# A change to a kernel

A Trainium2 kernel in raw Bass. Each change is traced through the code before it is run; then its result is given, and at the end why.

## The inputs

From the reference program:

~~~python
D_MODEL = 1024
BATCH = 1
SEQ = 256
DEPTH = 2
CHUNK = 64
MIX_WIDTH = D_MODEL
RWKV_HEADS = 8
RWKV_HEAD_DIM = 64
RWKV_WIDTH = RWKV_HEADS * RWKV_HEAD_DIM
DECAY_LORA = 64
ICL_LORA = 64
GATE_LORA = 128
RWKV_IN = 3 * RWKV_WIDTH + DECAY_LORA + ICL_LORA + GATE_LORA
RET_HEADS = 4
RET_QK_DIM = 64
RET_V_DIM = 128
RET_QK_WIDTH = RET_HEADS * RET_QK_DIM
RET_V_WIDTH = RET_HEADS * RET_V_DIM
RET_IN = 2 * RET_QK_WIDTH + 2 * RET_V_WIDTH
PROJ_WIDTH = RWKV_IN + RET_IN
D_FF = 2816
ROPE_BASE = 10000.0
NORM_EPS = 1e-6
LN_X_EPS = 64e-5
HEAD_DIM = 64
A_Q_HEADS = 8
A_KV_HEADS = 2
A_GROUP = A_Q_HEADS // A_KV_HEADS
WINDOW = 128
BLOCK = 128
ROPE_THETA = 500000.0
ROPE_DIM = HEAD_DIM // 4
A_WIDTH = A_Q_HEADS * HEAD_DIM
KV_WIDTH = A_KV_HEADS * HEAD_DIM
B_GROUPS = 8
B_GROUP_DIM = 64
B_WIDTH = B_GROUPS * B_GROUP_DIM
CHUNK_2 = 128
EVEN_IN_WIDTH = A_WIDTH + 2 * KV_WIDTH + 2 * B_WIDTH
EVEN_MIX_WIDTH = A_WIDTH + B_WIDTH
POOL_WINDOWS = (2, 4, 8, 16)
MEM_LEN = 256
def setup_inputs(seed=0):
    out = dict(first_inputs(seed))
    for name, value in second_inputs(seed + 1).items():
        if name != "x":
            out[name + "_2"] = value
    return out
def setup_inputs(seed=0):
    import zlib
    import numpy as np
    out = dict(_drawn_inputs(seed))
    spreads = {}
    factors = {'ln_x_b': 2.745,
     'l0_sinks_2': 8.0,
     'l0_sgu_ln_g_2': 2.97,
     'l0_sgu_ln_b_2': 8.0,
     'l1_ln3_b_2': 2.861}
    for name, (base, spread) in spreads.items():
        noise = np.random.default_rng([zlib.crc32(name.encode()), seed]).standard_normal(out[name].shape)
        drawn = base * np.exp(spread * noise) if base else spread * noise
        out[name] = __import__('jax').numpy.asarray(drawn.astype(out[name].dtype))
    for name, factor in factors.items():
        out[name] = (out[name] * factor).astype(out[name].dtype)
    return out
~~~

## The kernel

This version passes the check below. Parts that the changes do not touch are left out, as marked.

~~~python
from contextlib import ExitStack
import numpy as np
import concourse.bass as bass
from concourse import mybir
F32 = mybir.dt.float32
F32R = mybir.dt.float32r
BF16 = mybir.dt.bfloat16
I32 = mybir.dt.int32
ALU = mybir.AluOpType
ACT = mybir.ActivationFunctionType
AX = mybir.AxisListType
ds = bass.ds
P = 128
D = 1024
S = 256
NT = S // P
KB = D // P
DEPTH = 2
FF = 2816
# ... lines 20 to 32 left out
STEPS_FFN = FF // P
TURNS_FFN = STEPS_FFN // 2
T_IDENT, T_CUMI, T_CUMX, T_TOT, T_LMASK, T_LEV, T_ROT, T_DIST = 0, 128, 256, 384, 392, 904, 1672, 1800
# ... lines 36 to 46 left out
W0 = 448
# ... lines 48 to 51 left out
NE = 16
# ... lines 53 to 67 left out
PAIR_CHUNKS = 12
PC = PAIR_CHUNKS * NP
NSLOT = 3
UNIT_BANKS = (0, 1, 2, 3, 5, 6)
# ... lines 72 to 109 left out
    to = np.arange(S)[None, :]
# ... lines 111 to 120 left out
    r[:, R_ID:R_ID + NE] = np.arange(NE)
    r[:, R_RANK:R_RANK + NE * NE] = np.arange(NE * NE) // NE
    return t.astype(np.float32)
VEC_LAYER = 63
RSQ = 7
# ... lines 126 to 132 stand in the diff
NORMS = 3 * DEPTH + 1
MASKS = ((0, 0), (1, 0), (0, 1), (1, 1)) + tuple((lev, hf) for lev in range(2, 6) for hf in range(2))
SHIFTS = 5
LAST_TURN = 20
def both_blocks(nc, A, out):
    ctx = ExitStack()
    with ctx:
        def sb(name, shape, dt=F32):
            return ctx.enter_context(nc.sbuf_tensor(name, shape, dt))
        def sem(name):
            return ctx.enter_context(nc.semaphore(name))
        PS = ctx.enter_context(nc.psum_tensor("PS", [P, 8, 512], F32))
        tab = sb("tab", [P, T_RES])
        x = sb("x", [P, NT, D])
# ... lines 147 to 154 stand in the diff
        gain = sb("gain", [P, 2, D])
        raw = sb("raw", [P, 3, 2, 1024])
        whi = sb("whi", [P, 3, 1024], F32R)
        wlo = sb("wlo", [P, 3, 1024], F32R)
        gs = sb("gs", [P, 2, S])
        h32 = sb("h32", [P, 2, S])
        hTh = sb("hTh", [P, 2, S], F32R)
        hTl = sb("hTl", [P, 2, S], F32R)
        rws = sb("rws", [P, KB, 2, NE], F32R)
        zero = sb("zero", [P, 512], BF16)
        rs_in = sb("rs_in", [P, 16])
        rs_out = sb("rs_out", [P, 16])
        neg_half = sb("neg_half", [P, 16])
        spare16 = sb("spare16", [P, 16])
        root = sb("root", [P, NT])
        gainT = sb("gainT", [P, 3 * KB])
        gainT_all = sb("gainT_all", [P, NORMS * KB])
        bonus = sb("bonus", [P, 16])
        decC = sb("decC", [P, 16])
        proj_at = nc.sbuf_base
        proj = sb("proj", [P, NT, PROJ])
        par = sb("par", [P, 5, RW])
        RA_at = nc.sbuf_base
        RA = sb("RA", [P, 5376])
        RB_at = nc.sbuf_base
        RB = sb("RB", [P, 5888])
        gt = sb("gt", [P, NT, RW])
        tl_at = nc.sbuf_base
        tl = sb("tl", [P, 4, NT, RW])
        at = nc.alloc_sbuf_tensor_at
        memh = at("memh", [P, KB, S], F32R, offset=proj_at)
        meml = at("meml", [P, KB, S], F32R, offset=proj_at + 4 * KB * S)
        xrh = at("xrh", [P, NT, D], F32R, offset=xn_at)
        xrl = at("xrl", [P, NT, D], F32R, offset=tl_at)
        pick = at("pick", [P, NT, SLOTS], F32R, offset=gain_at)
        pickT = at("pickT", [P, NB, S], F32R, offset=RA_at + 4 * 2048)
        xgh = at("xgh", [P, KB, LARGE], F32R, offset=proj_at)
        xgl = at("xgl", [P, KB, LARGE], F32R, offset=RB_at)
        pairs_at = (proj_at + 4 * KB * LARGE, RB_at + 4 * KB * LARGE)
        xgp = [at(f"xgp{n}", [P, KB, 2 * P], F32, offset=pairs_at[n]) for n in range(2)]
# ... lines 195 to 211 left out
        ident = tab[:, T_IDENT:T_IDENT + P]
# ... lines 213 to 221 left out
        root_row = RB[:, 3072:3328]
        scaled = RB[:, 3328:4352].rearrange("p (j n) -> p j n", j=2)
# ... lines 224 to 277 left out
        iota, before, ones = (rt_tab[:, c0:c0 + P] for c0 in (R_IOTA, R_BEFORE, R_ONE))
# ... lines 279 to 313 left out
        xT_dve = sem("xT_dve")
        rw_split = sem("rw_split")
        mem_split = sem("mem_split")
        raw_in = [[sem(f"{m}_in{n}") for n in range(2)] for m in ("gate", "up", "down")]
        hi_done = [sem(f"{m}_hi") for m in ("gate", "up", "down")]
        lo_done = [sem(f"{m}_lo") for m in ("gate", "up", "down")]
        used = [sem(f"{m}_used") for m in ("gate", "up", "down")]
# ... lines 321 to 324 left out
        root_spread = sem("root_spread")
        gu_scaled = sem("gu_scaled")
        silu_ready = sem("silu_ready")
        h_ready = sem("h_ready")
        hT_ready = sem("hT_ready")
# ... lines 330 to 332 left out
        chunk_used = sem("chunk_used")
# ... lines 334 to 450 left out
        def hold(eng, signal, value):
            eng.wait_ge(signal, value)
            eng.sem_inc(paces[eng.engine], 1)
        def chain(eng, signal, start):
            def step(ins):
                step.n += 1
                ins.then_inc(signal, 1)
                eng.wait_ge(signal, start + step.n)
# ... lines 459 to 464 left out
        def _(sp):
            sp.dma_start(ident, A["tables"][:, T_IDENT:T_IDENT + P]).then_inc(start_in, 16)
# ... lines 467 to 545 left out
            for l in range(DEPTH):
# ... lines 547 to 601 left out
                def pair_load(c):
                    p, part, slot = c // PAIR_CHUNKS, c % PAIR_CHUNKS, c % NSLOT
# ... lines 604 to 610 left out
                    for e in range(2):
                        dst = ring[2 * slot + e][:]
                        if part < 8:
                            sp.dma_start(dst.rearrange("p (k f) -> p k f", k=2), half_of("e_up" if part < 4 else "e_gate", at_p[e], part % 4)).then_inc(p_in[slot], 16)
                        else:
                            sp.dma_start(dst, rows_of(at_p[e], part - 8)).then_inc(p_in[slot], 16)
# ... lines 617 to 666 left out
        def _(pool):
# ... lines 668 to 671 left out
            with pool.Fori(0, DEPTH) as l:
# ... lines 673 to 676 left out
                for t in range(NT):
                    for lev, hf in MASKS:
# ... lines 679 to 686 left out
                        nc.gpsimd.tensor_tensor(Aoff[lev % 2][:, hs], Lm[:, hs, 0:P], mask.unsqueeze(1).to_broadcast([P, 4, P]),
                                                ALU.mult).then_inc(aoff_ready, 1)
                    rsqrt(RSQ * l + 3 + t, 0, RH)
                rsqrt(RSQ * l + 5, RH, 2 * RH)
                rsqrt(RSQ * l + 6, 0, NT, root)
            rsqrt(RSQ * DEPTH, 0, NT, root)
            rsqrt(RSQ * DEPTH + 1, 0, 16)
            with pool.Fori(0, 3 * DEPTH) as k:
                for t in range(NT):
                    rsqrt(RSQ * DEPTH + 2 + 2 * k + t, t, t + 1)
        @block.scalar
        def _(act):
# ... lines 699 to 702 left out
            def turn_split(r):
                for b in range(4):
                    act.wait_ge(xT_psum, 4 * r + b + 1)
                    nc.scalar.activation(xTh[:, 2 * b:2 * b + 2, :].rearrange("p k s -> p (k s)"), PS[:, 4 + b, :], ACT.Copy).then_inc(xT_act, 1)
            def turn_scaled(r, gains, banks=range(4), at=4):
                for b in banks:
                    act.wait_ge(xT_psum, 4 * r + b + 1)
                    for i in range(2):
                        k = 2 * b + i
                        last = nc.scalar.activation(xTh[:, k, :], PS[:, at + b, i * S:(i + 1) * S], ACT.Copy, scale=gains[:, k:k + 1])
# ... lines 713 to 715 left out
                    nc.scalar.activation(xn[:, t], x[:, t], ACT.Square, scale=1.0 / 32, accum_out=rs_in[:, t:t + 1]).then_inc(sq_done, 1)
            def split(m, turn, j, slot=None, past=0):
                act.wait_ge(raw_in[m][j], 16 * (turn + past) + 16)
                if slot is None:
                    act.wait_ge(used[m], 2 * turn + j + 1)
# ... lines 721 to 748 stand in the diff
                n = 0
                def split_e():
                    nonlocal n
                    act.wait_ge(e_raw_in(n), 16 * (t_end + NC // NRAW * l + n // NRAW + 1))
                    if n < 3:
                        act.wait_ge(used[n], 2 * t_end + 1)
                    elif n < NW:
# ... lines 756 to 760 left out
                def silu_e(i):
                    act.wait_ge(e_used, NC * l + gate_end(i))
                    nc.scalar.activation(gsf[0:CAPS[i]], PS[0:CAPS[i], GB, :], ACT.Silu).then_inc(e_silu, 1)
# ... lines 764 to 774 left out
                for p in range(NP):
                    for s in range(3):
# ... lines 777 to 780 left out
                        if s == 2:
                            act.wait_ge(p_used, PC * l + PAIR_CHUNKS * p + 8)
                            nc.scalar.activation(gsp, PS[:, 7, :], ACT.Silu).then_inc(e_silu, 1)
                        if u + 1 < STEPS_D:
                            split(0, turn + j, 1 - j, past=past)
# ... lines 786 to 794 left out
                        act.wait_ge(used[1], 2 * turn + j + 1 + 1)
                        nc.scalar.activation(gs[:, j], PS[:, 4 + j, 0:S], ACT.Silu).then_inc(silu_ready, 1)
# ... lines 797 to 838 left out
            with act.Fori(0, DEPTH) as l:
# ... lines 840 to 845 left out
                def split_mix(q, width):
                    act.wait_ge(chunk_in[q % 4], 16 * (10 * l + q // 4) + 16)
                    if q == 0:
                        act.wait_ge(used[2], 2 * (t0 + TURNS_FFN))
                    if q == 2:
                        act.wait_ge(used[2], 2 * (t0 + TURNS_FFN) + 1)
                    if q > 2:
                        act.wait_ge(chunk_used, 40 * l + q + 2)
                    nc.scalar.activation(whi[:, MIX_SLOT[q % 3], 0:2 * width], raw[:, q % 4 // 2, q % 2, 0:2 * width], ACT.Copy).then_inc(chunk_hi, 1)
                def turn_out(part):
                    for i in (2 * part, 2 * part + 1):
                        b = TURN_OUT[i]
                        act.wait_ge(xT_psum, 4 * (4 * l + 2) + i + 1)
                        nc.scalar.activation(xTh[:, 2 * b:2 * b + 2, :].rearrange("p k s -> p (k s)"), PS[:, 4 + b, :], ACT.Copy).then_inc(xT_act, 1)
                def evac_in(n):
                    act.wait_ge(group_done, 10 * l + n + 1 + CR)
                    if n == 0:
                        act.wait_ge(rs_given, RSQ * l + 2)
# ... lines 864 to 867 left out
                def shift_rows(n):
                    cols = shift_cols(n)
                    act.wait_ge(group_out, 10 * l + n + 1 + CR)
# ... lines 871 to 912 left out
                act.wait_ge(group_out, 10 * l + 8 + CR)
                nc.scalar.activation(proj[:, :, GCOL:PROJ], proj[:, :, GCOL:PROJ], ACT.Silu).then_inc(ret_g, 1)
# ... lines 915 to 921 left out
                for t in range(NT):
# ... lines 923 to 938 left out
                    for hf in range(2):
                        rows = slice(64 * hf, 64 * hf + 64)
# ... lines 941 to 946 left out
                    act.wait_ge(y_psum, 2 * l + t + 1)
                    nc.scalar.activation(xn[:, t, 0:RW], PS[:, 1, :], ACT.Copy).then_inc(y_ready, 1)
                for q in range(35, 38):
                    split_mix(q, 512)
                turn_out(1)
# ... lines 952 to 958 stand in the diff
                ffn(t0 + TURNS_FFN)
                nc.scalar.activation(gainT[:], gainT_all[:, 3 * KB:6 * KB], ACT.Copy).then_inc(gain_turned, 1)
            def gains(k, g, b):
                act.wait_ge(norm_done, k + 1)
                act.dma_start(gain[:, 0], g.partition_broadcast(P)).then_inc(gain_in[0], 16)
                act.dma_start(gain[:, 1], b.partition_broadcast(P)).then_inc(gain_in[1], 16)
            def evac(n, dst, rooted=False):
                act.wait_ge(group_done, n + 1 + CR)
                b = 2 * (n % 2)
                if rooted:
                    for t in range(NT):
                        last = nc.scalar.activation(dst[:, t], PS[:, b + t, 0:dst.shape[2]], ACT.Copy, scale=root[:, t:t + 1])
# ... lines 971 to 974 left out
            def evac_turned(n, dst, j):
                act.wait_ge(group_done, n + 1 + CR)
                b = 2 * (n % 2)
                nc.scalar.activation(dst[:, 4 * j:4 * j + 4, :].rearrange("p k s -> p (k s)"), PS[:, b:b + 2, :].rearrange("p b n -> p (b n)"),
                                     ACT.Copy).then_inc(group_out, 1)
            q = 40 * DEPTH
            def split_chunks(count, width=512):
                nonlocal q
# ... lines 983 to 991 stand in the diff
                if l:
                    gains(3 * l, A[f"l{l}_ln1_g_2"], A[f"l{l}_ln1_b_2"])
                n = 20 + 14 * l
                r = 10 if l == 0 else 15
                if l == 0:
                    for j in range(4):
                        split_chunks(4 if j < 3 else 2, W0)
                        if j == 0:
                            act.wait_ge(rs_given, RSQ * DEPTH + 1)
                        evac(n + j, hid[:, :, j * W0:(j + 1) * W0], True)
# ... lines 1002 to 1009 left out
                    act.wait_ge(group_out, n + CR)
                    nc.scalar.activation(hid[:, :, 768:1792], hid[:, :, 768:1792], ACT.Gelu_apprx_tanh).then_inc(hid_act, 1)
                else:
                    n += 4
                    for j in range(2):
                        split_chunks(4 if j == 0 else 2)
# ... lines 1016 to 1104 left out
        def _(dve):
            nc.vector.memset(zero[:], 0.0).then_inc(setup, 1)
# ... lines 1107 to 1109 left out
            dve.sem_inc(hT_ready, CR)
            for m in range(3):
                dve.sem_inc(lo_done[m], CR)
            dve.sem_inc(chunk_lo, 4)
# ... lines 1114 to 1118 left out
            def turn_scaled(r, gains, banks=range(4), at=4):
                for b in banks:
                    dve.wait_ge(xT_act, 4 * r + b + 1)
                    for i in range(2):
                        k = 2 * b + i
                        last = nc.vector.scalar_tensor_tensor(out=xTl[:, k, :], in0=PS[:, at + b, i * S:(i + 1) * S], scalar=gains[:, k:k + 1],
                                                              in1=xTh[:, k, :].bitcast(F32), op0=ALU.mult, op1=ALU.subtract)
                    last.then_inc(xT_dve, 1)
            def turn_rows(r, dst):
                dve.sem_inc(xn_ready, 2)
                for b in (1, 3):
                    dve.wait_ge(xT_psum, 4 * r + b + 1)
                    nc.vector.tensor_copy(dst[:, 2 * b:2 * b + 2, :].rearrange("p k s -> p (k s)"), PS[:, 4 + b, :]).then_inc(xT_dve, 2)
            def turn_split(r, between=None):
                for b in range(4):
# ... lines 1134 to 1136 left out
                    f = slice(2 * b, 2 * b + 2)
                    nc.vector.tensor_tensor(xTl[:, f, :].rearrange("p k s -> p (k s)"), PS[:, 4 + b, :],
                                            xTh[:, f, :].rearrange("p k s -> p (k s)").bitcast(F32), ALU.subtract).then_inc(xT_dve, 1)
            def split_chunk(ns, c, width):
                dve.wait_ge(chunk_hi, 4 * ns + c + 1)
                nc.vector.tensor_tensor(wlo[:, SPLIT_AT[c], 0:2 * width], raw[:, c // 2, c % 2, 0:2 * width],
                                        whi[:, SPLIT_AT[c], 0:2 * width].bitcast(F32), ALU.subtract).then_inc(chunk_lo, 1)
            def split(m, turn, j, slot=None):
# ... lines 1145 to 1169 stand in the diff
                        ffn_step(t0 + g, j)
                ffn_step(t0 + TURNS_FFN - 1, 0)
                ffn_step(t0 + TURNS_FFN - 1, 1, False)
                dve.wait_ge(tile_done, n + 1)
                for t in range(NT):
                    if t:
                        dve.wait_ge(used[2], 2 * (t0 + TURNS_FFN) + 1)
                    nc.vector.scalar_tensor_tensor(out=x[:, t], in0=acc[:, t * D:(t + 1) * D], scalar=0.5, in1=x[:, t], op0=ALU.mult, op1=ALU.add)\
                        .then_inc(xn_ready, 1)
            def heads(ap):
                return ap.rearrange("p t (h n) -> p t h n", h=RH)
            def per_head(ap):
                return ap.rearrange("p (t h) -> p t h", t=NT).unsqueeze(3).to_broadcast([P, NT, RH, RN])
            def row(ap):
                return ap.unsqueeze(1).to_broadcast([P, NT, ap.shape[1]])
            dve.wait_ge(start_in, 16 * (2 + NORMS))
            dve.sem_inc(xn_ready, NT)
            TTop = nc.vector.tensor_tensor
            with dve.Fori(0, DEPTH) as l:
                own = chain(dve, vec, l * VEC_LAYER)
                t0 = 2 * TURNS_FFN * l
                split(0, t0, 0)
                turn_scaled(4 * l, gainT[:, 0:KB])
                split(1, t0, 0)
                ask_root(3 * l)
                ffn(own, t0, 2 * l)
                def split_mix(q, width):
                    dve.wait_ge(chunk_hi, 40 * l + q + 1)
                    w = MIX_SLOT[q % 3]
                    nc.vector.tensor_tensor(wlo[:, w, 0:2 * width], raw[:, q % 4 // 2, q % 2, 0:2 * width],
                                            whi[:, w, 0:2 * width].bitcast(F32), ALU.subtract).then_inc(chunk_lo, 1)
# ... lines 1201 to 1221 left out
                for n in range(1, 8):
# ... lines 1223 to 1233 left out
                    if n == 2:
                        dve.sem_inc(shifted, 1)
# ... lines 1236 to 1240 left out
                    if n == 6:
# ... lines 1242 to 1248 left out
                        dve.wait_ge(group_out, 10 * l + 6 + CR)
# ... lines 1250 to 1263 left out
                def turn_out(part):
                    for i in (2 * part, 2 * part + 1):
                        f = slice(2 * TURN_OUT[i], 2 * TURN_OUT[i] + 2)
                        dve.wait_ge(xT_act, 4 * (4 * l + 2) + i + 1)
                        TTop(xTl[:, f, :].rearrange("p k s -> p (k s)"), PS[:, 4 + TURN_OUT[i], :],
                             xTh[:, f, :].rearrange("p k s -> p (k s)").bitcast(F32), ALU.subtract).then_inc(xT_dve, 1)
# ... lines 1270 to 1338 left out
                for t in range(NT):
# ... lines 1340 to 1379 left out
                    else:
                        head_scale(0)
                        dve.sem_inc(xn_ready, 1)
                    for hf in range(2):
# ... lines 1384 to 1395 left out
                        dve.sem_inc(z_state, 1)
# ... lines 1397 to 1404 left out
                dve.sem_inc(xn_ready, 1)
                turn_out(1)
                for j in range(2):
# ... lines 1408 to 1412 left out
                    dve.wait_ge(group_done, 10 * l + 8 + j + 1 + CR)
                    xs = x[:, :, j * 512:(j + 1) * 512]
                    TTop(xs, xs, PS[:, OUT_BANK[j]:OUT_BANK[j] + 2, :], ALU.add).then_inc(group_out, 1)
                    dve.wait_ge(group_out, 10 * l + 8 + j + 1 + CR)
                    dve.sem_inc(xn_ready, 1)
# ... lines 1418 to 1425 left out
            def layer_norm(k, r):
# ... lines 1427 to 1434 left out
                dve.sem_inc(norm_done, 1)
            q = 40 * DEPTH
            def split_chunks(count, width=512):
                nonlocal q
                for _ in range(count):
                    split_chunk(q // 4, q % 4, width)
                    q += 1
            def turn_for_group(r, width=512, turned=True):
                if turned:
                    dve.sem_inc(xn_ready, 2)
                split_chunks(1, width)
                turn_split(r, lambda: split_chunks(1, width))
            def residual(n, k):
# ... lines 1448 to 1452 left out
                dve.wait_ge(group_done, n + 1 + CR)
                xs = x[:, :, 0:512]
                nc.vector.scalar_tensor_tensor(out=xs, in0=xs, scalar=ALPHA, in1=PS[:, 0:2, :], op0=ALU.mult, op1=ALU.add).then_inc(group_out, 1)
                dve.wait_ge(group_out, n + 1 + CR)
# ... lines 1457 to 1460 left out
                for t in range(NT):
                    if t == 0:
                        dve.wait_ge(tile_done, 2 * DEPTH + k + 1)
                    else:
                        dve.wait_ge(group_done, n + 2 + CR)
# ... lines 1466 to 1469 left out
                dve.sem_inc(group_out, 1)
# ... lines 1471 to 1474 left out
            def window_attention():
# ... lines 1476 to 1506 left out
                dve.wait_ge(group_out, 24 + CR)
# ... lines 1508 to 1566 left out
            def memory_attention(l):
                def ask(h):
# ... lines 1569 to 1595 left out
            def experts(l):
# ... lines 1597 to 1608 left out
                dve.sem_inc(re_asked, 1)
# ... lines 1610 to 1673 left out
                for m in range(2):
                    split(m, t0, 0)
# ... lines 1676 to 1696 left out
                    dve.wait_ge(eo_hi, NB * l + NP + i + 1)
                    hi, lo, b0 = out_of(i)
                    TTop(lo[0:R], PS[0:R, b0:b0 + 2, :].rearrange("p b n -> p (b n)"), hi[0:R].bitcast(F32), ALU.subtract).then_inc(eo_lo, 1)
                def pair_out(p):
                    dve.wait_ge(eo_hi, NB * l + p + 1)
# ... lines 1702 to 1710 stand in the diff
                    TTop(hTl[:, j], h32[:, j], hTh[:, j].bitcast(F32), ALU.subtract).then_inc(hT_ready, 1)
                dve.wait_ge(wrow_ready, l + 1)
                for p in range(NP):
                    for s in range(3):
                        u = 3 * p + s
# ... lines 1716 to 1722 left out
                        if u + 1 < STEPS_D:
                            split(0, turn + j, 1 - j)
                            split(1, turn + j, 1 - j)
# ... lines 1726 to 1729 left out
                        split(2, turn, j)
# ... lines 1731 to 1770 left out
            for l in range(DEPTH):
# ... lines 1772 to 1778 left out
                else:
# ... lines 1780 to 1783 left out
                    for j in range(2):
                        turn_scaled(16, pscale, range(2 * j, 2 * j + 2), 0)
                        dve.wait_ge(xT_dve, 4 * 16 + 2 * j + 2)
                        dve.sem_inc(group_out, 1)
                    dve.sem_inc(xn_ready, 2)
# ... lines 1789 to 1807 left out
        def _(pe):
            mm = nc.tensor.matmul
            pe.wait_ge(setup, 3)
            for m in range(3):
                pe.sem_inc(used[m], 1)
            pe.sem_inc(chunk_used, 4)
            pe.sem_inc(group_done, CR)
            pe.sem_inc(group_out, CR)
            def keep_busy(rounds, bank=7):
                with pe.Fori(0, rounds):
                    for _ in range(8):
                        mm(PS[:, bank, :], zero[:, 0:P], zero[:], start=True, stop=True)
            def warm(count, bank=5):
                for _ in range(count):
                    mm(PS[:, bank, :], zero[:, 0:P], zero[:], start=True, stop=True)
            def turn_x(r, halves=False):
                for part in range(2):
                    pe.wait_ge(xn_ready, 2 * r + part + 1)
                    for k in range(4 * part, 4 * part + 4) if halves else range(KB):
                        for t in range(NT) if halves else (part,):
                            last = nc.tensor.transpose(PS[:, 4 + k // 2, (2 * (k % 2) + t) * P:(2 * (k % 2) + t + 1) * P], x[:, t, k * P:(k + 1) * P], ident)
# ... lines 1829 to 1832 left out
            def turn_rows(r, src=xn, wait=True):
                pe.wait_ge(xn_ready, 2 * r + 2)
                for b in range(4):
                    for n in range(4):
                        last = nc.tensor.transpose(PS[:, 4 + b, n * P:(n + 1) * P], src[:, n % 2, (2 * b + n // 2) * P:(2 * b + n // 2 + 1) * P], ident)
                    last.then_inc(xT_psum, 1)
                if wait:
                    turned(r)
# ... lines 1841 to 1863 stand in the diff
                    ts = slice(t * P, (t + 1) * P)
                    for n in range(2):
                        out_, ns = PS[:, 2 * t + n, :], slice(n * 512, (n + 1) * 512)
                        mm(out_, hTh[:, j, ts], whi[:, slot, ns], start=opens, stop=False, skip_group_check=True)
                        mm(out_, hTh[:, j, ts], wlo[:, slot, ns], start=False, stop=False, skip_group_check=True)
                        last = mm(out_, hTl[:, j, ts], whi[:, slot, ns], start=False, stop=False, skip_group_check=True)
                    if ends and t == 0:
                        last.then_inc(tile_done, 1)
                last.then_inc(used[2], 1)
# ... lines 1873 to 1887 stand in the diff
                down(t0 + TURNS_FFN - 1, 1, ends=True)
            def count(l):
                pe.wait_ge(routed, 8 * l + 2)
                for t in range(NT):
                    last = mm(PS[:, UB, 0:NE], ones, sel[:, t * NE:(t + 1) * NE], start=(t == 0), stop=(t == 1))
# ... lines 1893 to 1898 left out
            def gather(l):
                for part, end in enumerate(PICKED):
                    pe.wait_ge(routed, 8 * l + 5 + part)
                    for b in range(PICKED[part - 1] if part else 0, end):
                        for t in range(NT):
                            c0 = b % 2 * S + t * P
                            last = nc.tensor.transpose(PS[0:ROWS[b], TURN_BANKS[b // 2], c0:c0 + P],
                                                       pick[:, t, BLOCK_AT[b]:BLOCK_AT[b + 1]].bitcast(F32), ident)
                        if b % 2 or b == NB - 1:
                            last.then_inc(pickT_psum, 1)
                for e in range(ND):
                    for t in range(NT):
                        c0 = e * S + t * P
                        row = PS[:, 7, c0:c0 + P] if e < 2 else PS[:, 6, t * P:(t + 1) * P]
                        last = mm(row, wr[:, t * NE + e:t * NE + e + 1].to_broadcast([P, P]), ident, start=True, stop=True)
                last.then_inc(rt_psum, 1)
                mm(PS[:, UB, 64:64 + NE], zero[:, 0:P], zero[:, 0:NE], start=True, stop=False, skip_group_check=True)
                for i in range(NL):
                    for t in range(NT):
                        c = t * NE + ND + i
                        mm(PS[0:CAPS[i], UB, 64 + ND + i:65 + ND + i], pick[:, t, SLOT_AT[i]:SLOT_AT[i + 1]].bitcast(F32), wr[:, c:c + 1],
                           start=False, stop=False, skip_group_check=True)
                for p in range(NP):
                    for t in range(NT):
                        for e in range(2):
                            c, c0 = t * NE + ND + NL + 2 * p + e, LARGE + P * p + HALF * e
                            last = mm(PS[HALF * e:HALF * e + HALF, UB, 64 + ND + NL + p:65 + ND + NL + p], pick[:, t, c0:c0 + HALF].bitcast(F32), wr[:, c:c + 1],
                                      start=False, stop=False, skip_group_check=True)
                last.then_inc(rt_psum, 1)
                pe.wait_ge(xr_split, 2 * l + 2)
                for u in range(UNITS):
                    ks, bank = slice(u // 4 * P, (u // 4 + 1) * P), UNIT_BANKS[u % 6]
# ... lines 1931 to 1951 left out
            def experts(l):
# ... lines 1953 to 2005 left out
                def pair_chunk(p, c):
                    at_c = PAIR_CHUNKS * p + c
                    slot = at_c % NSLOT
                    pe.wait_ge(p_in[slot], 32 * (PC // NSLOT * l + at_c // NSLOT + 1))
# ... lines 2010 to 2013 left out
                    for k in range(2):
                        for e in range(2):
                            rows, cs = slice(HALF * e, HALF * e + HALF), slice(k * 512, (k + 1) * 512)
                            if c < 8:
                                kk_, c0 = 2 * (c % 4) + k, P * (p % 2) + HALF * e
                                last = mm(PS[rows, 6 + c // 4, :], xgp[p // 2][:, kk_, c0:c0 + HALF], ring[2 * slot + e][:, cs], start=(kk_ == 0), stop=(kk_ == KB - 1),
                                          skip_group_check=True)
# ... lines 2021 to 2056 left out
                pe.wait_ge(hT_ready, 2 * t_end + 1)
                up_or_gate(0, UB, 0, 2)
                down(t_end - 1, 1)
                for i in range(NL + 1):
                    if i < NL:
# ... lines 2062 to 2066 left out
                        else:
                            pair_scatter(NP - 1)
                            pe.wait_ge(hT_ready, 2 * t_end + 2)
# ... lines 2070 to 2079 left out
            def group_end(n4):
                pe.wait_ge(chunk_used, 4 * n4 + 4 + 4)
                pe.sem_inc(group_done, 1)
            def group(n, n4, ns, slot, width, at=SPLIT_AT, of=(xTh, xTl), r=None, tiles=False):
                pe.wait_ge(group_out, n + 1)
                for c in range(4):
                    pe.wait_ge(chunk_lo, 4 * ns + c + 1 + 4)
                    if r is not None:
                        pe.wait_ge(xT_dve, 4 * r + c + 1)
                    for t in range(NT):
                        if tiles and c == 3 and t:
                            last.then_inc(tile_done, 1)
                        for i in range(2):
                            out_, k, ts, ws = PS[:, 2 * slot + t, 0:width], 2 * c + i, slice(t * P, (t + 1) * P), slice(i * width, (i + 1) * width)
                            mm(out_, of[0][:, k, ts], whi[:, at[c], ws], start=(k == 0), stop=False)
                            mm(out_, of[0][:, k, ts], wlo[:, at[c], ws], start=False, stop=False)
                            last = mm(out_, of[1][:, k, ts], whi[:, at[c], ws], start=False, stop=(k == KB - 1))
                    last.then_inc(chunk_used, 1)
                group_end(n4)
            def mix_at(n):
                return tuple(MIX_SLOT[(4 * n + c) % 3] for c in range(4))
            keep_busy(2)
            pe.wait_ge(start_in, 16 * (2 + NORMS))
            nc.tensor.transpose(PS[:, 3, 0:NORMS * KB], gain_rows, ident[0:NORMS * KB, 0:NORMS * KB]).then_inc(gain_psum, 1)
# ... lines 2104 to 2110 stand in the diff
                    group(10 * l + n, 10 * l + n, 10 * l + n, n % 2, GW, mix_at(n), r=4 * l + 1 if n == 0 else None)
                    if n == 3:
                        pe.wait_ge(lora_act, 2 * l + 2)
                        pe.wait_ge(shifted, l + 1)
                        for b in range(2):
                            for t in range(NT):
                                last = nc.tensor.transpose(PS[:, 4, (2 * b + t) * P:(2 * b + t + 1) * P], proj[:, t, 1536 + b * P:1536 + (b + 1) * P], ident)
                        last.then_inc(lT_psum, 1)
                    if n == 4:
                        pe.wait_ge(lT_ready, l + 1)
                        pe.wait_ge(param_in, 176 * l + 176)
                        for t in range(NT):
                            ts = slice(t * P, (t + 1) * P)
# ... lines 2124 to 2154 left out
                pe.wait_ge(group_out, 10 * l + 8 + CR)
# ... lines 2156 to 2198 left out
                for t in range(NT):
# ... lines 2200 to 2254 left out
                    for hf in range(2):
# ... lines 2256 to 2282 left out
                        for q in range(4):
                            qs = slice(q * P, (q + 1) * P)
# ... lines 2285 to 2287 left out
                    for h in range(RH):
                        b, q = 64 * (h % 2), h // 2
                        hs = slice(h * RN, (h + 1) * RN)
                        mm(PS[:, 1, hs], Lm[:, h, 128:256], U[:, hs], start=(h == 0), stop=False, skip_group_check=True)
                        mm(PS[:, 1, hs], Lm[:, h, 384:512], v[h], start=False, stop=False, skip_group_check=True)
                    for q in range(4):
                        for hf in range(2):
                            ch = 2 * t + hf
                            if ch:
                                last = mm(PS[64 * hf:64 * hf + 64, 1, q * P:(q + 1) * P], ARTs[t][:, q, P + 64 * hf:P + 64 * hf + 64],
                                          Zs[:, ch - 1, q, :], start=False, stop=False, skip_group_check=True)
                    last.then_inc(y_psum, 1)
                for i, (j, c) in enumerate(OUT_CHUNKS):
# ... lines 2301 to 2304 left out
                    pe.wait_ge(xT_dve, 4 * (4 * l + 2) + TURN_OUT.index(c) + 1)
                    w = MIX_SLOT[(32 + i) % 3]
                    for t in range(NT):
                        for k in (2 * c, 2 * c + 1):
                            out_, ts, ws = PS[:, OUT_BANK[j] + t, :], slice(t * P, (t + 1) * P), slice((k % 2) * 512, (k % 2 + 1) * 512)
                            mm(out_, xTh[:, k, ts], whi[:, w, ws], start=(k == 4), stop=False)
                            mm(out_, xTh[:, k, ts], wlo[:, w, ws], start=False, stop=False)
                            last = mm(out_, xTl[:, k, ts], whi[:, w, ws], start=False, stop=(k == 3))
                    last.then_inc(chunk_used, 1)
                    if i == 5 or i == 7:
# ... lines 2315 to 2321 stand in the diff
                nonlocal n4, ns
                group(n, n4, ns, n % 2, width, of=of, r=r, tiles=tiles)
                n4, ns = n4 + 1, ns + 1
            def memory_values(n):
                nonlocal n4
                slot = n % 2
                pe.wait_ge(group_out, n + 1)
                for c in range(4):
                    pe.wait_ge(chunk_in[c], 16 * n4 + 16)
                    w = chunk_raw(c, 2, 512)
                    for t in range(NT):
                        for i in range(2):
                            last = mm(PS[:, 2 * slot + t, :], memT[:, 2 * c + i, t * P:(t + 1) * P], w[:, i, :],
                                      start=(c == 0 and i == 0), stop=(c == 3 and i == 1))
                    last.then_inc(chunk_used, 1)
                group_end(n4)
                n4 += 1
            def group_turned(n, split, of=(xTh, xTl), r=None):
                nonlocal n4, ns
                slot = n % 2
                pe.wait_ge(group_out, n + 1)
                for c in range(4):
                    if r is not None:
                        pe.wait_ge(xT_dve, 4 * r + c + 1)
                    if split:
# ... lines 2347 to 2350 left out
                    for f in range(4):
                        out_ = PS[:, 2 * slot + f // 2, (f % 2) * S:(f % 2 + 1) * S]
                        for i in range(2):
                            k, ws = 2 * c + i, slice(i * 512 + f * P, i * 512 + (f + 1) * P)
                            opens, closes = k == 0 and f % 2 == 0, k == KB - 1
                            if split:
                                mm(out_, whi[:, SPLIT_AT[c], ws], of[0][:, k, :], start=opens, stop=False, skip_group_check=True)
                                mm(out_, whi[:, SPLIT_AT[c], ws], of[1][:, k, :], start=False, stop=False, skip_group_check=True)
                                last = mm(out_, wlo[:, SPLIT_AT[c], ws], of[0][:, k, :], start=False, stop=closes, skip_group_check=True)
                            else:
                                last = mm(out_, w[:, i, f * P:(f + 1) * P], memT[:, k, :], start=opens, stop=closes, skip_group_check=True)
                    last.then_inc(chunk_used, 1)
# ... lines 2363 to 2367 left out
            for l in range(DEPTH):
# ... lines 2369 to 2375 left out
                if l == 0:
# ... lines 2377 to 2411 left out
                    pe.wait_ge(group_out, n + CR)
# ... lines 2413 to 2419 left out
                    for h in range(QH):
                        ks = slice(640 + 64 * (h // 4), 704 + 64 * (h // 4))
# ... lines 2422 to 2428 left out
                else:
                    pe.wait_ge(pool_in, 32)
                    pe.wait_ge(group_out, n + CR)
# ... lines 2432 to 2438 left out
                    for j in range(2):
                        pe.wait_ge(group_out, n + 1)
                        for g in range(2):
# ... lines 2442 to 2448 left out
                            last.then_inc(chunk_used, 1)
                        pe.wait_ge(chunk_used, 4 * n4 + 2 * j + 2 + 4)
                        pe.sem_inc(group_done, 1)
                        pe.sem_inc(xT_psum, 2)
# ... lines 2453 to 2463 left out
                for h in range(XH):
                    pe.wait_ge(group_out, n - 1 + h // 2 + CR)
# ... lines 2466 to 2488 left out
                for k in range(KB):
                    out_, both = PS[0:2 * NE, 0, 0:S], rws[:, k].rearrange("p c e -> p (c e)")
                    if k % 2 == 0:
                        pe.wait_ge(xT_dve, 4 * (r + 2) + k // 2 + 1)
# ... lines 2493 to 2499 left out
                if l == 0:
# ... lines 2501 to 2507 left out
                    pe.wait_ge(group_out, 38 + CR)
# ... lines 2509 to 2540 left out
~~~

## The check

Each version is built for the chip and then run in the instruction-level simulator with its race detector on. The run must end, and the outputs must be finite and agree with the reference within bounds. A version can fail by a data race, a semaphore race, a deadlock, NaN or inf, wrong values, a read of memory that it has not written, or a refusal by the build. The simulator fills memory that was never written with NaN and refuses most reads of bytes that still belong to an earlier tile.

## Change 1, to the kernel above

~~~diff
--- before.py
+++ after.py
@@ -126,7 +126,7 @@
 SPLIT_AT = (0, 1, 2, 1)
 CR = 2
 ORDER = (3, 4, 1, 2, 0, 5, 6, 7)
-MIX_SLOT = (2, 0, 1)
+MIX_SLOT = (2, 1, 0)
 OUT_CHUNKS = ((0, 2), (0, 3), (1, 2), (1, 3), (0, 0), (0, 1), (1, 0), (1, 1))
 OUT_BANK = (2, 6)
 TURN_OUT = (2, 3, 0, 1)
@@ -147,8 +147,8 @@
         xn_at = nc.sbuf_base
         xn = sb("xn", [P, NT, D])
         xT_at = nc.sbuf_base
-        xTh = sb("xTh", [P, KB, S], F32R)
-        xTl = sb("xTl", [P, KB, S], F32R)
+        xT2 = sb("xT2", [P, 2, KB, S], F32R)
+        xTh, xTl = xT2[:, 0], xT2[:, 1]
         solve_a = nc.alloc_sbuf_tensor_at("solve_a", [P, KB * S], F32, offset=xT_at)
         solve_b = nc.alloc_sbuf_tensor_at("solve_b", [P, KB * S], F32, offset=xT_at + 4 * KB * S)
         gain_at = nc.sbuf_base
@@ -721,28 +721,34 @@
                 nc.scalar.activation(whi[:, m if slot is None else slot], raw[:, m, j], ACT.Copy).then_inc(hi_done[m], 1)
             def first_split(turn, past=0):
                 for m in range(2):
-                    if m == 1:
+                    if m == 0:
                         act.wait_ge(used[2], 2 * turn + 1)
                     split(m, turn, 0, past=past)
             def split_chunk(n4, c, width):
                 act.wait_ge(chunk_in[c], 16 * n4 + 16)
                 act.wait_ge(chunk_used, 4 * n4 + c + (3 if c % 2 else 1))
                 nc.scalar.activation(whi[:, SPLIT_AT[c], 0:2 * width], raw[:, c // 2, c % 2, 0:2 * width], ACT.Copy).then_inc(chunk_hi, 1)
-            def step(turn, j, more=True, ffn=False):
+            def step(turn, j, more=True):
+                gate, up = (PS[:, 4 + 2 * j + m, S:2 * S] for m in range(2))
+                act.wait_ge(used[0], 2 * turn + j + 1 + 1)
+                nc.scalar.activation(scaled[:, j, 0:S], gate, ACT.Copy).then_inc(silu_ready, 1)
                 if more:
-                    for m in range(2):
-                        split(m, turn + j, 1 - j)
+                    split(0, turn + j, 1 - j)
+                else:
+                    split(2, turn, j, 0)
+                act.wait_ge(gu_scaled, 8 * turn + 4 * j + 2)
+                nc.scalar.activation(gs[:, j], scaled[:, j, 0:S], ACT.Silu).then_inc(silu_ready, 1)
                 act.wait_ge(used[1], 2 * turn + j + 1 + 1)
-                if ffn:
-                    act.wait_ge(gu_scaled, 2 * turn + j + 1)
-                nc.scalar.activation(gs[:, j], scaled[:, j, 0:S] if ffn else PS[:, 4 + j, 0:S], ACT.Silu).then_inc(silu_ready, 1)
-                split(2, turn, j, 1 if ffn and not more else None)
+                nc.scalar.activation(scaled[:, j, S:2 * S], up, ACT.Copy).then_inc(silu_ready, 1)
+                if more:
+                    split(1, turn + j, 1 - j)
+                    split(2, turn, j)
             def ffn(t0):
                 with act.Fori(0, TURNS_FFN - 1) as g:
                     for j in range(2):
-                        step(t0 + g, j, ffn=True)
-                step(t0 + TURNS_FFN - 1, 0, ffn=True)
-                step(t0 + TURNS_FFN - 1, 1, False, ffn=True)
+                        step(t0 + g, j)
+                step(t0 + TURNS_FFN - 1, 0)
+                step(t0 + TURNS_FFN - 1, 1, False)
             def experts(l):
                 t0 = 4 * TURNS_FFN + ND * TURNS_E * l
                 t_end = t0 + ND * TURNS_E
@@ -952,7 +958,7 @@
                 for q in range(38, 40):
                     split_mix(q, 512)
                 for m in range(2):
-                    act.wait_ge(chunk_used, 40 * l + 38 + m + 4)
+                    act.wait_ge(chunk_used, 40 * l + 39 + 4)
                     split(m, t0 + TURNS_FFN, 0)
                 turn_scaled(4 * l + 3, gainT[:, 2 * KB:3 * KB])
                 squares()
@@ -983,9 +989,8 @@
                 for _ in range(count):
                     split_chunk(q // 4, q % 4, width)
                     q += 1
-            split_chunks(1, W0)
             act.wait_ge(used[2], 8 * TURNS_FFN + 1)
-            split_chunks(1, W0)
+            split_chunks(2, W0)
             turn_scaled(8, gainT_all[:, 6 * KB:7 * KB])
             squares()
             for l in range(DEPTH):
@@ -1145,25 +1150,38 @@
                 w = m if slot is None else slot
                 dve.wait_ge(hi_done[m], 2 * turn + j + 1)
                 nc.vector.tensor_tensor(wlo[:, w], raw[:, m, j], whi[:, w].bitcast(F32), ALU.subtract).then_inc(lo_done[m], 1)
-            def ffn_step(turn, j, more=True, ahead=False):
-                if more and not ahead:
-                    for m in range(2):
-                        split(m, turn + j, 1 - j)
-                dve.wait_ge(used[1], 2 * turn + j + 2)
-                nc.vector.tensor_tensor(scaled[:, j].rearrange("p (m s) -> p m s", m=2), PS[:, 4 + j, :].rearrange("p (m s) -> p m s", m=2),
-                                        root_row.unsqueeze(1).to_broadcast([P, 2, S]), ALU.mult).then_inc(gu_scaled, 1)
-                dve.wait_ge(silu_ready, 2 * turn + j + 1)
-                nc.vector.tensor_tensor(h32[:, j], gs[:, j], scaled[:, j, S:2 * S], ALU.mult)
-                nc.vector.tensor_tensor(hTh[:, j], gs[:, j], scaled[:, j, S:2 * S], ALU.mult).then_inc(h_ready, 1)
+            def ffn_step(turn, j, more=True, rooted=None):
+                gate, up = (PS[:, 4 + 2 * j + m, 0:S] for m in range(2))
+                g, u = (scaled[:, j, m * S:(m + 1) * S] for m in range(2))
+                dve.wait_ge(silu_ready, 6 * turn + 3 * j + 1)
+                nc.vector.tensor_tensor(g, gate, g, ALU.add).then_inc(gu_scaled, 1)
+                if rooted:
+                    split(0, turn + j, 1 - j)
+                    rooted()
+                dve.wait_ge(gu_scaled, 8 * turn + 4 * j + 1)
+                nc.vector.tensor_tensor(g, g, root_row, ALU.mult).then_inc(gu_scaled, 1)
+                if more and not rooted:
+                    split(0, turn + j, 1 - j)
+                elif not more:
+                    split(2, turn, j, 0)
+                dve.wait_ge(silu_ready, 6 * turn + 3 * j + 2)
+                nc.vector.tensor_tensor(gs[:, j], gs[:, j], root_row, ALU.mult).then_inc(gu_scaled, 1)
+                dve.wait_ge(silu_ready, 6 * turn + 3 * j + 3)
+                nc.vector.tensor_tensor(u, up, u, ALU.add).then_inc(gu_scaled, 1)
+                dve.wait_ge(gu_scaled, 8 * turn + 4 * j + 4)
+                nc.vector.tensor_tensor(h32[:, j], gs[:, j], u, ALU.mult)
+                nc.vector.tensor_tensor(hTh[:, j], gs[:, j], u, ALU.mult).then_inc(h_ready, 1)
                 dve.wait_ge(h_ready, 2 * turn + j + 1)
                 nc.vector.tensor_tensor(hTl[:, j], h32[:, j], hTh[:, j].bitcast(F32), ALU.subtract).then_inc(hT_ready, 1)
-                split(2, turn, j, None if more else 1)
+                if more:
+                    split(1, turn + j, 1 - j)
+                    split(2, turn, j)
             def ffn(own, t0, n):
-                for m in range(2):
-                    split(m, t0, 1)
-                dve.wait_ge(root_spread, n + 1)
-                own(nc.vector.tensor_copy(root_row, PS[:, 6, 0:S]))
-                ffn_step(t0, 0, ahead=True)
+                def root_copied():
+                    dve.wait_ge(root_spread, 2 * n + 1)
+                    own(nc.vector.tensor_copy(root_row, PS[:, 3, 0:S]))
+                    dve.sem_inc(root_spread, 1)
+                ffn_step(t0, 0, rooted=root_copied)
                 ffn_step(t0, 1)
                 with dve.Fori(1, TURNS_FFN - 1) as g:
                     for j in range(2):
@@ -1702,9 +1720,9 @@
                     TTop(pol[:], PS[:, 6:8, :].rearrange("p b n -> p (b n)"), poh[:].bitcast(F32), ALU.subtract).then_inc(eo_lo, 1)
                 def dense_hidden(u):
                     n_, j = 2 * t0 + u, u % 2
-                    dve.wait_ge(silu_ready, n_ + 1)
+                    dve.wait_ge(silu_ready, 8 * STEPS_FFN + n_ + 1)
                     TTop(uw[:], PS[:, 4 + j, S:2 * S], wrow[:, u // (2 * TURNS_E)], ALU.mult).then_inc(gu_scaled, 1)
-                    dve.wait_ge(gu_scaled, n_ + 1)
+                    dve.wait_ge(gu_scaled, 12 * STEPS_FFN + n_ + 1)
                     TTop(h32[:, j], gs[:, j], uw[:], ALU.mult)
                     TTop(hTh[:, j], gs[:, j], uw[:], ALU.mult).then_inc(h_ready, 1)
                     dve.wait_ge(h_ready, n_ + 1)
@@ -1841,23 +1859,33 @@
             def turned(r):
                 pe.wait_ge(xT_act, 4 * r + 4)
                 hold(pe, xT_dve, 4 * r + 4)
-            def gate_up_half(turn, j, m, r=None):
+            def gate_up_half(turn, j, m):
                 pe.wait_ge(lo_done[m], 2 * turn + j + 1 + CR)
                 if m == 0:
                     pe.wait_ge(hT_ready, 2 * turn + j + 1)
                 for k in range(KB):
-                    if r is not None and m == 0 and k % 2 == 0:
-                        pe.wait_ge(xT_dve, 4 * r + k // 2 + 1)
                     out_, ks = PS[:, 4 + j, m * S:(m + 1) * S], slice(k * P, (k + 1) * P)
                     mm(out_, whi[:, m, ks], xTh[:, k, :], start=(k == 0), stop=False)
                     mm(out_, whi[:, m, ks], xTl[:, k, :], start=False, stop=False)
                     last = mm(out_, wlo[:, m, ks], xTh[:, k, :], start=False, stop=(k == KB - 1))
                 last.then_inc(used[m], 1)
-            def gate_up(turn, j, r=None):
+            def gate_or_up(turn, j, m, r=None):
+                pe.wait_ge(lo_done[m], 2 * turn + j + 1 + CR)
+                if m == 0:
+                    pe.wait_ge(hT_ready, 2 * turn + j + 1)
+                both, first = PS[:, 4 + 2 * j + m, :], PS[:, 4 + 2 * j + m, 0:S]
+                for k in range(KB):
+                    if r is not None and m == 0 and k % 2 == 0:
+                        pe.wait_ge(xT_dve, 4 * r + k // 2 + 1)
+                    ks = slice(k * P, (k + 1) * P)
+                    mm(both, whi[:, m, ks], xT2[:, :, k, :], start=(k == 0), stop=False, skip_group_check=True)
+                    last = mm(first, wlo[:, m, ks], xTh[:, k, :], start=False, stop=(k == KB - 1), skip_group_check=True)
+                last.then_inc(used[m], 1)
+            def gate_up(turn, j):
                 for m in range(2):
-                    gate_up_half(turn, j, m, r)
+                    gate_or_up(turn, j, m)
             def down(turn, j, opens=False, ends=False):
-                slot = 1 if ends else 2
+                slot = 0 if ends else 2
                 pe.wait_ge(lo_done[2], 2 * turn + j + 1 + CR)
                 pe.wait_ge(hT_ready, 2 * turn + j + 1 + CR)
                 for t in range(NT):
@@ -1873,15 +1901,21 @@
             def step(turn, j):
                 gate_up(turn + j, 1 - j)
                 down(turn, j)
-            def ffn(t0, r, ask):
-                for b in range(4):
+            def ffn(t0, r, ask, nth):
+                for b in range(3):
                     mm(PS[:, b, :], zero[:, 0:P], zero[:], start=True, stop=False, skip_group_check=True)
-                gate_up(t0, 0, r)
+                gate_or_up(t0, 0, 0, r)
                 pe.wait_ge(rs_given, ask + 1)
                 for t in range(NT):
-                    last = mm(PS[:, 6, t * P:(t + 1) * P], root[:, t:t + 1].to_broadcast([P, P]), ident, start=True, stop=True)
+                    last = mm(PS[:, 3, t * P:(t + 1) * P], root[:, t:t + 1].to_broadcast([P, P]), ident, start=True, stop=True)
                 last.then_inc(root_spread, 1)
-                with pe.Fori(0, TURNS_FFN - 1) as g:
+                gate_or_up(t0, 0, 1)
+                gate_up(t0, 1)
+                pe.wait_ge(root_spread, 2 * nth + 2)
+                mm(PS[:, 3, :], zero[:, 0:P], zero[:], start=True, stop=False, skip_group_check=True)
+                down(t0, 0)
+                step(t0, 1)
+                with pe.Fori(1, TURNS_FFN - 1) as g:
                     for j in range(2):
                         step(t0 + g, j)
                 step(t0 + TURNS_FFN - 1, 0)
@@ -2104,7 +2138,7 @@
             with pe.Fori(0, DEPTH) as l:
                 turn_x(4 * l)
                 pe.wait_ge(gain_turned, l + 1)
-                ffn(2 * TURNS_FFN * l, 4 * l, RSQ * l)
+                ffn(2 * TURNS_FFN * l, 4 * l, RSQ * l, 2 * l)
                 turn_x(4 * l + 1)
                 warm(3, 0)
                 for n in range(8):
@@ -2315,7 +2349,7 @@
                         pe.wait_ge(chunk_used, 40 * l + 32 + i + 1 + 4)
                         pe.sem_inc(group_done, 1)
                 turn_x(4 * l + 3, True)
-                ffn(2 * TURNS_FFN * l + TURNS_FFN, 4 * l + 3, RSQ * l + 6)
+                ffn(2 * TURNS_FFN * l + TURNS_FFN, 4 * l + 3, RSQ * l + 6, 2 * l + 1)
             n4 = 10 * DEPTH
             ns = 10 * DEPTH
             def group2(n, width, of=(xTh, xTl), r=None, tiles=False):
~~~

### Trace

1. The hunks in order.
- `MIX_SLOT` becomes (2,1,0).
- `xTh`/`xTl` become halves of one tensor `xT2`.
- ACT: `first_split` moves its `used[2]` wait to m=0. `step` gives three `silu_ready` increments and works through `scaled`. The gate and up splits after q=38/39 get one shared wait. The `used[2]` wait precedes both W0 chunks.
- DVE: `ffn_step` gives four `gu_scaled` increments and reads banks 4+2j+m. `root_copied` reads bank 3 and increments `root_spread`. `dense_hidden` gets new offsets.
- PE: `gate_or_up` uses 512 columns, the last `down` uses slot 0, and the root spread uses bank 3, which is zeroed later.

2. `MIX_SLOT`. With 22 steps per FFN, `used[2]` starts at 1 and reaches 2*(t0+11)+1 after the last down. Chunk q=0 goes to slot 2 and waits 2*(t0+11), so every slot-2 down is finished. Chunk q=1 goes to slot 1, whose last reader is the last up; ACT has already waited for `used[1]` of that step. Chunk q=2 goes to slot 0, which the last down now reads, and waits 2*(t0+11)+1. At the end q=37, 38, 39 fall in slots 1, 0, 2. The gate split needs chunk 38 used, count 39 (+4); the up split needs only 38. Both wait `40 * l + 39 + 4`. Slot 2 is refilled only after `used[0]` of the new FFN, which PE issues after chunk 39. All three slots are covered.

3. Slot 0 after an FFN. Does the next layer's gate split overwrite the last down's weights? `first_split` now waits `used[2]` at 2*turn+1 before m=0. Its call for the layer start is on left-out lines, but the waits shown are only made earlier. In the tail, the wait for `8 * TURNS_FFN + 1` (4 FFNs of 22 downs, plus 1 = 89) stands before chunk 0, into slot 0. Covered.

4. `xT2`. [P,2,8,256] occupies the same 16 KiB; `xT2[:, 1]` starts at 4*KB*S, where `solve_b` lies. Every printed use indexes or rearranges it, which an access pattern permits.

5. `gate_or_up` arithmetic. `both` gets whi*[xTh | xTl] over one 2 KiB bank, and `first` adds wlo*xTh. The k=0 matmul has start and covers 512 columns, so every bit is set and later ones add. The Trainium skill limits an output to one bank and the moving operand to 512 columns; both are exactly met. The moving operand is [P,2,256] with partition in dim 0 and 512 elements, against a flat output of 512. Its columns run hi then lo, as the output needs. Halves summed: whi*xTh + wlo*xTh + whi*xTl, the earlier three products.

6. First gate against the transposes in banks 4 to 7. Gate (t0,0) writes bank 4 after `xT_dve` 4r+1: DVE has read bank 4, and it waited for ACT. Each k pair waits for its own hi and lo. After k=7 all four banks are read, so up in 5 and step 1 in 6 and 7 are free.

7. Bank reuse. Step s uses banks 4+2j and 5+2j. Gate s waits `hT_ready` s+1; it begins at CR=2, so step s-2 has finished. That step's DVE add of `up` precedes its hT, and ACT's copies precede the adds through `silu_ready`. For s=2: value 3, so step 0 is done. Bank 4 is never read by ACT and DVE at once: DVE waits `silu_ready` 6*turn+3j+1 first, and 3 for `up`. One PSUM input per DVE add is legal.

8. Counts. Turn 0, j=0: ACT waits `used[0]` 2 (1 + one gate), copies, silu=1. DVE adds, gu=1; waits 1; multiplies by root, gu=2. ACT waits 2, Silu, silu=2. DVE multiplies gs by root, gu=3; waits silu 3; adds, gu=4; waits 4; makes h. Step 1 starts at silu 3 and gu 4, matching 3j and 4j. Middle turn 5, j=1: bases 33 and 44 after 11 steps, matching 30+3 and 40+4. Last, turn 43, j=1: bases 261 and 348, ending at 264 and 352. `dense_hidden` with n_=88 waits 8*22+88+1 = 265 and 12*22+88+1 = 353. Both match.
The value is silu(root*g)*root*u, equal to the former silu(root*g)*(root*u).

9. Overwrites of SBUF. ACT's next write to `scaled[:, j]` follows `used[0]` of step s, hence `hT_ready` of s-2, hence the last h read. ACT's next write to `gs[:, j]` follows a later DVE increment. `root_row` is used after `own`, which waits on `vec`; one `own` per FFN remains, so the layer's `vec` count holds.

10. Root spread. Does a shared semaphore let a wait be met by either engine? For FFN n PE raises 2n to 2n+1; DVE waits 2n+1, copies bank 3, waits through `own`, and raises it to 2n+2; PE waits 2n+2 before zeroing bank 3 and before any later increment. The increments alternate strictly. Between them PE writes only banks 5, 6 and 7. Bank 3's earlier content was read before `gain_turned` or `xn_ready`.

11. Deadlock at the start. PE needs `lo_done[0]` for step 1: ACT's split(0) follows its first copy, and DVE splits before `rooted()`. `lo_done[1]` for step 1 needs hTl of step 0, which needs gate, up and root of step 0, all issued earlier on PE. `down(t0,0)` follows split(2), whose `used[2]` wait is met. Middle: split(2) of s needs down s-1, which PE issues before gate s+1. No cycle. SP's reload order is left out.

12. Last step. ACT puts the down weights into slot 0 after `used[0]` of the last gate; DVE splits likewise after `hi_done[2]`. PE's `down(..., ends=True)` reads slot 0 after `lo_done[2]`. Agreement on all three engines. The final read of banks 0 to 3 keeps its `tile_done` and `used[2]` waits.

13. Experts. Printed expert code on ACT and DVE reads `PS[:, 4 + j, ...]`, the layout of the kept `gate_up_half`; PE's expert calls are left out. `step` with the old default path has no printed caller there.

14. Weighing. No printed line leaves an access open. The riskiest new access is bank 3, spread and then turned into an accumulator, closed by `pe.wait_ge(root_spread, 2 * nth + 2)` after DVE's `own`. Remaining doubt is the builder's view of the 3-D moving operand and the left-out callers. The forecast is a pass.

Verdict before the run: it passes the check (chance of passing: 80 in 100).

### Result

The version passed the check. It also gave the right result on a Trainium2 chip.

## Why change 1 passed

A near version read memory that it had not written, or went out of bounds:

~~~text
RuntimeError: Attempt to read data for sbuf tensor xT2_49 (id: 11) accessed memory that's potentially conflicting with
  - xTh (line 141, 
~~~

From that version to this one:

~~~diff
--- before.py
+++ after.py
@@ -148,7 +148,6 @@
         xn = sb("xn", [P, NT, D])
         xT_at = nc.sbuf_base
-        xTh = sb("xTh", [P, KB, S], F32R)
-        xTl = sb("xTl", [P, KB, S], F32R)
-        xT2 = nc.alloc_sbuf_tensor_at("xT2", [P, 2, KB, S], F32R, offset=xT_at)
+        xT2 = sb("xT2", [P, 2, KB, S], F32R)
+        xTh, xTl = xT2[:, 0], xT2[:, 1]
         solve_a = nc.alloc_sbuf_tensor_at("solve_a", [P, KB * S], F32, offset=xT_at)
         solve_b = nc.alloc_sbuf_tensor_at("solve_b", [P, KB * S], F32, offset=xT_at + 4 * KB * S)
~~~

The riskiest new access is the moving operand `xT2[:, :, k, :]` in `gate_or_up`, one read over both halves. ACT writes those bytes as `xTh[:, k, :]` and DVE as `xTl[:, k, :]`.

The line that keeps the read right is `xTh, xTl = xT2[:, 0], xT2[:, 1]`. The halves are views of one allocation, so every write to them is a write to `xT2`, under the name that the matmul reads. The order comes from `pe.wait_ge(xT_dve, 4 * r + k // 2 + 1)`; DVE raises that count only after waiting for `xT_act`, so both halves are in place.

The near version kept `xTh` and `xTl` as tensors of their own and laid `xT2` over them with `alloc_sbuf_tensor_at` at `xT_at`. The addresses agree, but the bytes belonged to `xTh` when `xT2` was read. The message names that pair: a read of `xT2_49` "potentially conflicting with" `xTh`. The deciding rule is the simulator's ownership rule, as the check and the message state it. Whether the near version gives right values on a chip was not run.

The product also holds: the 512-column matmul fills one PSUM bank, and the two column halves are added later by ACT's copy and DVE's add.

The trace in hindsight. The forecast was right. Step 4 met the deciding place, one tensor with two indexed halves, but checked only offsets and access patterns. It did not ask under which name the bytes are written and read, which is what the near version failed on. Steps 3, 5, 6, 8 and 10 close the other main risks; their counts hold on recount: 89, 33 and 44, 264 and 352, 265 and 353.

Step 14 placed the main risk in bank 3 and not in the moving operand, where the near version failed.

Steps 3, 11 and 13 leaned on left-out lines: the call of `first_split`, SP's reload order and PE's expert calls. The pass settles, for this check, those doubts and the builder's acceptance of the 3-D moving operand. The chip run separately showed a right result.

To carry over. When a change makes one instruction read two buffers as one, check that their writers use views of the same allocation as the reader; this simulator accepts an overlay such as `solve_a`, but refuses most reads through it of bytes that were written as another tensor.
